# Block 0's fixed admission mask for the sparse heads: on-chip construction in place of a DRAM constant

A Trainium2 kernel in raw Bass, reviewed for correctness before it was run.

## The reference

~~~python
import jax, jax.numpy as jnp
from jax import lax
import numpy as np
D_MODEL = 2048
BATCH = 1
SEQ = 512
DEPTH = 2
DEC_BATCH = 1
DEC_SEQ = 64
PAST_LEN = 256
CHUNK = 64
D_MIX = D_MODEL
HEAD_DIM = 128
D_LRU = D_MIX // 2
LRU_BLOCKS = 8
LRU_BLOCK = D_LRU // LRU_BLOCKS
CONV_W = 4
LRU_C = 8.0
D_BAND = D_MIX // 4
N_BAND_HEADS = D_BAND // HEAD_DIM
BAND_PAST_CHUNKS = 8
BAND_PAST = BAND_PAST_CHUNKS * CHUNK
REL_CLIP = 256
D_DSA = D_MIX - D_LRU - D_BAND
N_DSA_HEADS = D_DSA // HEAD_DIM
N_IDX_HEADS = 16
IDX_DIM = 64
TOPK_MAX = 256
Q_BLOCK = 128
ROPE_THETA = 500000.0
ROPE_FRAC = 4
EPS = 1e-6
NEG = -1e30
SPLITS = (D_LRU, D_LRU, D_BAND, D_BAND, D_BAND, D_BAND, D_DSA, D_DSA, D_DSA, D_DSA,
          N_IDX_HEADS * IDX_DIM, IDX_DIM, N_IDX_HEADS)
D_IN = sum(SPLITS)
kernel_name = 'hybrid_streaming_encoder_step'
def rmsnorm(x, g):
    xf = x.astype(jnp.float32)
    y = xf * lax.rsqrt(jnp.mean(xf * xf, axis=-1, keepdims=True) + EPS)
    return (y * g.astype(jnp.float32)).astype(x.dtype)
def modulate(x, c, g, w_ada, b_ada):
    mod = jnp.dot(jax.nn.silu(c), w_ada) + b_ada
    shift, scale, gate = jnp.split(mod, 3, axis=-1)
    h = rmsnorm(x, g) * (1 + scale[:, None]) + shift[:, None]
    return h, gate[:, None]
def project(h, w_in):
    u = jnp.dot(h, w_in)
    return jnp.split(u, np.cumsum(SPLITS)[:-1].tolist(), axis=-1)
def split_heads(t, n):
    return t.reshape(t.shape[:-1] + (n, t.shape[-1] // n))
def rope_partial(x, pos):
    d = x.shape[-1]
    r = d // ROPE_FRAC
    half = r // 2
    inv = ROPE_THETA ** (-jnp.arange(half, dtype=jnp.float32) / half)
    ang = pos.astype(jnp.float32)[:, None] * inv[None]
    cos = jnp.cos(ang)[:, None, :]
    sin = jnp.sin(ang)[:, None, :]
    xr = x[..., :r].astype(jnp.float32)
    x1, x2 = xr[..., :half], xr[..., half:]
    rot = jnp.concatenate([x1 * cos - x2 * sin, x2 * cos + x1 * sin], axis=-1).astype(x.dtype)
    return jnp.concatenate([rot, x[..., r:]], axis=-1)
def causal_conv(xp, w, b):
    T = xp.shape[1] - (CONV_W - 1)
    acc = xp[:, 0:T] * w[0]
    for j in range(1, CONV_W):
        acc = acc + xp[:, j:j + T] * w[j]
    return acc + b
def rglru(x, h0, w_rg, b_rg, w_ig, b_ig, lam):
    B, T, _ = x.shape
    xb = x.reshape(B, T, LRU_BLOCKS, LRU_BLOCK)
    r = jax.nn.sigmoid(jnp.einsum('btgi,gij->btgj', xb, w_rg).reshape(B, T, D_LRU) + b_rg)
    i = jax.nn.sigmoid(jnp.einsum('btgi,gij->btgj', xb, w_ig).reshape(B, T, D_LRU) + b_ig)
    log_a = -LRU_C * r.astype(jnp.float32) * jax.nn.softplus(-lam.astype(jnp.float32))
    a = jnp.exp(log_a)
    u = jnp.sqrt(-jnp.expm1(2.0 * log_a)) * (i * x).astype(jnp.float32)
    u = u.at[:, 0].add(a[:, 0] * h0)
    def comb(l, rr):
        return (l[0] * rr[0], rr[0] * l[1] + rr[1])
    _, h = lax.associative_scan(comb, (a, u), axis=1)
    return h
def band_attn_prompt(q, k, v, rel_bias):
    B, S, H, D = q.shape
    NC = S // CHUNK
    P = BAND_PAST_CHUNKS
    KB = (P + 1) * CHUNK
    qc = q.reshape(B, NC, CHUNK, H, D)
    pad = ((0, 0), (P * CHUNK, 0), (0, 0), (0, 0))
    kp = jnp.pad(k, pad).reshape(B, NC + P, CHUNK, H, D)
    vp = jnp.pad(v, pad).reshape(B, NC + P, CHUNK, H, D)
    kb = jnp.concatenate([kp[:, j:j + NC] for j in range(P + 1)], axis=2)
    vb = jnp.concatenate([vp[:, j:j + NC] for j in range(P + 1)], axis=2)
    qi = jnp.arange(CHUNK)
    kj = jnp.arange(KB)
    rel = qi[:, None] + P * CHUNK - kj[None]
    bias = rel_bias[:, jnp.clip(rel, -REL_CLIP, REL_CLIP) + REL_CLIP].astype(jnp.float32)
    valid = (jnp.arange(NC)[:, None] - P) * CHUNK + kj[None] >= 0
    s = jnp.einsum('bnqhd,bnkhd->bnhqk', qc, kb).astype(jnp.float32) * HEAD_DIM ** -0.5 + bias
    s = jnp.where(valid[None, :, None, None, :], s, NEG)
    p = jax.nn.softmax(s, axis=-1).astype(v.dtype)
    return jnp.einsum('bnhqk,bnkhd->bnqhd', p, vb).reshape(B, S, H * D)
def band_attn_sample(q, k, v, rel_bias, q_pos, k_pos):
    B, T = q.shape[:2]
    rel = q_pos[:, None] - k_pos[None]
    bias = rel_bias[:, jnp.clip(rel, -REL_CLIP, REL_CLIP) + REL_CLIP].astype(jnp.float32)
    s = jnp.einsum('bqhd,bkhd->bhqk', q, k).astype(jnp.float32) * HEAD_DIM ** -0.5 + bias
    p = jax.nn.softmax(s, axis=-1).astype(v.dtype)
    return jnp.einsum('bhqk,bkhd->bqhd', p, v).reshape(B, T, -1)
def dsa_attend(q, qi, w, k, v, ki, q_pos, k_pos, topk):
    sc = jnp.einsum('thd,sd->ths', qi, ki).astype(jnp.float32) * IDX_DIM ** -0.5
    score = jnp.einsum('ths,th->ts', jax.nn.relu(sc), w.astype(jnp.float32))
    adm = (k_pos[None, :] // CHUNK) <= (q_pos[:, None] // CHUNK)
    score = jnp.where(adm, score, NEG)
    vals, idx = lax.top_k(score, topk)
    sel = vals > NEG * 0.5
    ks = k[idx]
    vs = v[idx]
    s = jnp.einsum('thd,tkhd->htk', q, ks).astype(jnp.float32) * HEAD_DIM ** -0.5
    s = jnp.where(sel[None], s, NEG)
    p = jax.nn.softmax(s, axis=-1).astype(v.dtype)
    return jnp.einsum('htk,tkhd->thd', p, vs)
def dsa_prompt(q, qi, w, k, v, ki, topk):
    B, S = q.shape[:2]
    nb = S // Q_BLOCK
    pos = jnp.arange(S)
    def to_blocks(a):
        return jnp.moveaxis(a.reshape((B, nb, Q_BLOCK) + a.shape[2:]), 1, 0)
    def one_block(args):
        qb, qib, wb, pb = args
        f = lambda qq, qqi, ww, kk, vv, kki: dsa_attend(qq, qqi, ww, kk, vv, kki, pb, pos, topk)
        return jax.vmap(f)(qb, qib, wb, k, v, ki)
    o = lax.map(one_block, (to_blocks(q), to_blocks(qi), to_blocks(w), pos.reshape(nb, Q_BLOCK)))
    return jnp.moveaxis(o, 0, 1).reshape(B, S, -1)
def dsa_sample(q, qi, w, k, v, ki, q_pos, k_pos, topk):
    o = lax.map(lambda a: dsa_attend(a[0], a[1], a[2], a[3], a[4], a[5], q_pos, k_pos, topk),
                (q, qi, w, k, v, ki))
    return o.reshape(q.shape[0], q.shape[1], -1)
def merge(oa, ob, oc, za, zb, zc, g_branch, w_out):
    ga = g_branch[:D_LRU]
    gb = g_branch[D_LRU:D_LRU + D_BAND]
    gc = g_branch[D_LRU + D_BAND:]
    y = jnp.concatenate([rmsnorm(oa, ga) * jax.nn.silu(za),
                         rmsnorm(ob, gb) * jax.nn.silu(zb),
                         rmsnorm(oc, gc) * jax.nn.silu(zc)], axis=-1)
    return jnp.dot(y, w_out)
def prompt_layer(x, c, lp):
    (g_n, w_a, b_a, w_i, cw, cb, wrg, brg, wig, big, lam, relb, gbr, w_o) = lp
    B, S, _ = x.shape
    pos = jnp.arange(S)
    h, gate = modulate(x, c, g_n, w_a, b_a)
    xa, za, qb, kb, vb, zb, qc, kc, vc, zc, qi, ki, wi = project(h, w_i)
    xpad = jnp.concatenate([jnp.zeros((B, CONV_W - 1, D_LRU), xa.dtype), xa], axis=1)
    hs = rglru(causal_conv(xpad, cw, cb), jnp.zeros((B, D_LRU), jnp.float32), wrg, brg, wig, big, lam)
    qb = split_heads(qb, N_BAND_HEADS)
    kb = split_heads(kb, N_BAND_HEADS)
    vb = split_heads(vb, N_BAND_HEADS)
    ob = band_attn_prompt(qb, kb, vb, relb)
    qc = rope_partial(split_heads(qc, N_DSA_HEADS), pos)
    kc = rope_partial(split_heads(kc, N_DSA_HEADS), pos)
    vc = split_heads(vc, N_DSA_HEADS)
    qi = rope_partial(split_heads(qi, N_IDX_HEADS), pos)
    ki = rope_partial(ki[:, :, None], pos)[:, :, 0]
    oc = dsa_prompt(qc, qi, wi * N_IDX_HEADS ** -0.5, kc, vc, ki, min(TOPK_MAX, S // 4))
    out = merge(hs.astype(x.dtype), ob, oc, za, zb, zc, gbr, w_o)
    nbr = min(BAND_PAST, S)
    new = (xpad[:, -(CONV_W - 1):], hs[:, -1], kb[:, -nbr:], vb[:, -nbr:], kc, vc, ki)
    return x + gate * out, new
def sample_layer(x, c, st, lp):
    (g_n, w_a, b_a, w_i, cw, cb, wrg, brg, wig, big, lam, relb, gbr, w_o) = lp
    conv_s, lru_s, bk, bv, dk, dv, dik = st
    B, T, _ = x.shape
    P = dk.shape[1]
    W = bk.shape[1]
    pos = P + jnp.arange(T)
    h, gate = modulate(x, c, g_n, w_a, b_a)
    xa, za, qb, kb, vb, zb, qc, kc, vc, zc, qi, ki, wi = project(h, w_i)
    xpad = jnp.concatenate([conv_s.astype(xa.dtype), xa], axis=1)
    hs = rglru(causal_conv(xpad, cw, cb), lru_s.astype(jnp.float32), wrg, brg, wig, big, lam)
    qb = split_heads(qb, N_BAND_HEADS)
    kb = split_heads(kb, N_BAND_HEADS)
    vb = split_heads(vb, N_BAND_HEADS)
    kb_all = jnp.concatenate([bk.astype(kb.dtype), kb], axis=1)
    vb_all = jnp.concatenate([bv.astype(vb.dtype), vb], axis=1)
    ob = band_attn_sample(qb, kb_all, vb_all, relb, pos, P - W + jnp.arange(W + T))
    qc = rope_partial(split_heads(qc, N_DSA_HEADS), pos)
    kc = rope_partial(split_heads(kc, N_DSA_HEADS), pos)
    vc = split_heads(vc, N_DSA_HEADS)
    qi = rope_partial(split_heads(qi, N_IDX_HEADS), pos)
    ki = rope_partial(ki[:, :, None], pos)[:, :, 0]
    L = P + T
    kc_all = jnp.concatenate([dk.astype(kc.dtype), kc], axis=1)
    vc_all = jnp.concatenate([dv.astype(vc.dtype), vc], axis=1)
    ki_all = jnp.concatenate([dik.astype(ki.dtype), ki], axis=1)
    oc = dsa_sample(qc, qi, wi * N_IDX_HEADS ** -0.5, kc_all, vc_all, ki_all, pos, jnp.arange(L),
                    min(TOPK_MAX, L // 4))
    out = merge(hs.astype(x.dtype), ob, oc, za, zb, zc, gbr, w_o)
    new = (xpad[:, -(CONV_W - 1):], hs[:, -1], kb, vb, kc, vc, ki)
    return x + gate * out, new
def setup_inputs(seed: int = 0) -> dict:
    key = jax.random.key(seed)
    ks = jax.random.split(key, 32)
    f32 = jnp.float32
    def nrm(k, shape, s):
        return jax.random.normal(k, shape, f32) * s
    band_rows = min(BAND_PAST, PAST_LEN)
    return {
        'x_prompt': nrm(ks[0], (BATCH, SEQ, D_MODEL), 1.0),
        'x_sample': nrm(ks[1], (DEC_BATCH, DEC_SEQ, D_MODEL), 1.0),
        'c_prompt': nrm(ks[2], (BATCH, D_MODEL), 1.0),
        'c_sample': nrm(ks[3], (DEC_BATCH, D_MODEL), 1.0),
        'state_conv': nrm(ks[4], (DEPTH, DEC_BATCH, CONV_W - 1, D_LRU), 1.0),
        'state_lru': nrm(ks[5], (DEPTH, DEC_BATCH, D_LRU), 0.5),
        'cache_band_k': nrm(ks[6], (DEPTH, DEC_BATCH, band_rows, N_BAND_HEADS, HEAD_DIM), 1.0),
        'cache_band_v': nrm(ks[7], (DEPTH, DEC_BATCH, band_rows, N_BAND_HEADS, HEAD_DIM), 1.0),
        'cache_dsa_k': nrm(ks[8], (DEPTH, DEC_BATCH, PAST_LEN, N_DSA_HEADS, HEAD_DIM), 1.0),
        'cache_dsa_v': nrm(ks[9], (DEPTH, DEC_BATCH, PAST_LEN, N_DSA_HEADS, HEAD_DIM), 1.0),
        'cache_dsa_idx_k': nrm(ks[10], (DEPTH, DEC_BATCH, PAST_LEN, IDX_DIM), 1.0),
        'g_norm': 1.0 + nrm(ks[11], (DEPTH, D_MODEL), 0.02),
        'w_ada': nrm(ks[12], (DEPTH, D_MODEL, 3 * D_MODEL), 0.5 * D_MODEL ** -0.5),
        'b_ada': nrm(ks[13], (DEPTH, 3 * D_MODEL), 0.02),
        'w_in': nrm(ks[14], (DEPTH, D_MODEL, D_IN), D_MODEL ** -0.5),
        'conv_w': nrm(ks[15], (DEPTH, CONV_W, D_LRU), CONV_W ** -0.5),
        'conv_b': nrm(ks[16], (DEPTH, D_LRU), 0.02),
        'w_rg': nrm(ks[17], (DEPTH, LRU_BLOCKS, LRU_BLOCK, LRU_BLOCK), LRU_BLOCK ** -0.5),
        'b_rg': nrm(ks[18], (DEPTH, D_LRU), 0.02),
        'w_ig': nrm(ks[19], (DEPTH, LRU_BLOCKS, LRU_BLOCK, LRU_BLOCK), LRU_BLOCK ** -0.5),
        'b_ig': nrm(ks[20], (DEPTH, D_LRU), 0.02),
        'lru_lambda': jax.random.uniform(ks[21], (DEPTH, D_LRU), f32, 4.3, 9.0),
        'rel_bias': nrm(ks[22], (DEPTH, N_BAND_HEADS, 2 * REL_CLIP + 1), 0.5),
        'g_branch': 1.0 + nrm(ks[23], (DEPTH, D_MIX), 0.02),
        'w_out': nrm(ks[24], (DEPTH, D_MIX, D_MODEL), D_MIX ** -0.5),
        'g_final': 1.0 + nrm(ks[25], (D_MODEL,), 0.02),
    }
def reference(x_prompt, x_sample, c_prompt, c_sample, state_conv, state_lru, cache_band_k, cache_band_v,
              cache_dsa_k, cache_dsa_v, cache_dsa_idx_k, g_norm, w_ada, b_ada, w_in, conv_w, conv_b,
              w_rg, b_rg, w_ig, b_ig, lru_lambda, rel_bias, g_branch, w_out, g_final):
    xp = x_prompt
    xs = x_sample
    p_new = []
    s_new = []
    for l in range(DEPTH):
        lp = (g_norm[l], w_ada[l], b_ada[l], w_in[l], conv_w[l], conv_b[l], w_rg[l], b_rg[l],
              w_ig[l], b_ig[l], lru_lambda[l], rel_bias[l], g_branch[l], w_out[l])
        xp, pn = prompt_layer(xp, c_prompt, lp)
        st = (state_conv[l], state_lru[l], cache_band_k[l], cache_band_v[l],
              cache_dsa_k[l], cache_dsa_v[l], cache_dsa_idx_k[l])
        xs, sn = sample_layer(xs, c_sample, st, lp)
        p_new.append(pn)
        s_new.append(sn)
    y_prompt = rmsnorm(xp, g_final)
    y_sample = rmsnorm(xs, g_final)
    p_conv, p_lru, p_band_k, p_band_v, p_dsa_k, p_dsa_v, p_dsa_idx_k = [
        jnp.stack([t[j] for t in p_new], axis=0) for j in range(7)]
    s_conv, s_lru, s_band_k, s_band_v, s_dsa_k, s_dsa_v, s_dsa_idx_k = [
        jnp.stack([t[j] for t in s_new], axis=0) for j in range(7)]
    return (y_prompt, y_sample, p_conv, p_lru, p_band_k, p_band_v, p_dsa_k, p_dsa_v, p_dsa_idx_k,
            s_conv, s_lru, s_band_k, s_band_v, s_dsa_k, s_dsa_v, s_dsa_idx_k)
_drawn_inputs = setup_inputs
def setup_inputs(seed=0):
    import zlib
    import numpy as np
    out = dict(_drawn_inputs(seed))
    spreads = {}
    factors = {'b_rg': 8.0, 'b_ig': 7.882, 'g_branch': 6.601, 'g_final': 2.725}
    for name, (base, spread) in spreads.items():
        noise = np.random.default_rng([zlib.crc32(name.encode()), seed]).standard_normal(out[name].shape)
        drawn = base * np.exp(spread * noise) if base else spread * noise
        out[name] = __import__('jax').numpy.asarray(drawn.astype(out[name].dtype))
    for name, factor in factors.items():
        out[name] = (out[name] * factor).astype(out[name].dtype)
    return out
~~~

## The kernel before

This version passed the check below.

Parts that the change does not touch are left out, as marked.

~~~python
from contextlib import ExitStack
import concourse.bass as bass
import numpy as np
from concourse import mybir
F32 = mybir.dt.float32
F32R = mybir.dt.float32r
BF16 = mybir.dt.bfloat16
ALU = mybir.AluOpType
ACT = mybir.ActivationFunctionType
AX = mybir.AxisListType
P = 128
D_MODEL, SEQ, DEC, PAST, DEPTH = 2048, 512, 64, 256, 2
KT = D_MODEL // P
T = SEQ + DEC
HALF = T // 2
D_LRU, HEADS, HD = 1024, 4, 128
G = D_LRU // P
IDX_HEADS, IDX_DIM, TOPK, TOPK_S = 16, 64, 128, 80
CHUNK, CONV_W, EPS, NEG, TAKEN = 64, 4, 1e-6, -1e30, -3e38
REL = 256
D_IN = 7248
SCALE = float(HD) ** -0.5
IDX_SCALE = float(IDX_DIM) ** -0.5 * float(IDX_HEADS) ** -0.5
ROPE_THETA = 500000.0
KI = 0
QI = 1
LRU = QI + 8
HEAD = LRU + 2 * G
OUT = HEAD + 8 * 4
TILES = OUT + KT
RING = 4
KC = 4
CHUNKS = TILES * 4
USES = ((TILES + 1) // 2, TILES // 2)
COL_KI = 7168
COLS = {"qi": 6144, "xa": 0, "za": 1024}
ADA = 3 * KT
NEW_K = SEQ + PAST
KEYS = NEW_K + DEC
NS = PAST + DEC
W = SEQ + 3 + DEC + 1
S0 = SEQ + 3
WH = W // 2
ACC = {1: 0, 2: 256, 3: 640, 4: 1152}
SEL = {0: 0, 1: 128, 2: 384, 3: 768, 4: 1280}
NK = {0: 128, 1: 256, 2: 384, 3: 512, 4: NS}
NQ = {0: P, 1: P, 2: P, 3: P, 4: DEC}
# ... lines 48 to 52 left out
def build(nc, inp, out, scratch):
    with ExitStack() as ctx:
        def sb(name, shape, dt=F32):
            return ctx.enter_context(nc.sbuf_tensor(name, shape, dt))
        started = []
        start = {}
        def sem(name, at=0):
            start[name] = at
            s = ctx.enter_context(nc.semaphore(name))
# ... lines 62 to 75 left out
        acc = sb("acc", [P, 1472])
        selm = sb("selm", [P, 1600], BF16)
        kw_tok = sb("kw_tok", [P, 5, 80])
        ci = sb("ci", [P, 2, IDX_DIM])
# ... lines 80 to 85 left out
        ident = sb("ident", [P, P])
        ones = sb("ones", [P, P])
        swap_i = sb("swap_i", [P, P])
        swap_d = sb("swap_d", [32, 32])
# ... lines 90 to 132 left out
        proj = [ctx.enter_context(nc.psum_tensor(f"proj{b}", [P, 2, 512], F32)) for b in range(2)]
        misc = ctx.enter_context(nc.psum_tensor("misc", [P, 4, 512], F32))
# ... lines 135 to 138 left out
        x_in = [sem(f"x_in{s}") for s in range(4)]
        xt_made = sem("xt_made")
        xt_read = sem("xt_read")
        x_kept = sem("x_kept")
        x_whole = sem("x_whole")
        c_row_made = sem("c_row_made")
        c_ready = sem("c_ready")
        vec_in = sem("vec_in")
        vec_made = sem("vec_made")
        vec_ready = sem("vec_ready")
        ada_in = [sem(f"ada_in{s}") for s in range(4)]
        ada_used = sem("ada_used")
        mod_ready = sem("mod_ready")
        ss_made = sem("ss_made")
        ms_ready = sem("ms_ready")
        r_ready = sem("r_ready")
        norm_x = sem("norm_x")
        pad_ready = sem("pad_ready")
        h_split = sem("h_split")
        h_ready = sem("h_ready")
        raw_in = [sem(f"raw_in{s}") for s in range(RING)]
        hi_ready = sem("hi_ready")
        lo_ready = sem("lo_ready", RING)
        chunks_used = sem("chunks_used", RING)
        bank_free = [sem(f"bank_free{b}", 1) for b in range(2)]
        evac = sem("evac")
        swapped = sem("swapped")
        roped = sem("roped")
        rope_in = sem("rope_in")
        ci_in = sem("ci_in")
        ki_ready = sem("ki_ready")
        s_made = sem("s_made")
        s_read = sem("s_read", 1)
        idx_made = sem("idx_made", 1)
        idx_read = sem("idx_read", 1)
        relu_made = sem("relu_made")
        relu_used = sem("relu_used", 1)
        sel_ready = sem("sel_ready")
        t_made = sem("t_made", 1)
        t_read = sem("t_read", 1)
        exp_made = sem("exp_made")
        y_neg = sem("y_neg", 1)
        p_ready = sem("p_ready")
        o_made = sem("o_made", 1)
        o_read_a = sem("o_read_a", 1)
        o_read_v = sem("o_read_v", 1)
        zs_ready = sem("zs_ready", 1)
        gate_w_in = sem("gate_w_in")
        conv_ready = sem("conv_ready", 1)
        gates_made = sem("gates_made", 1)
        gates_read = sem("gates_read", 1)
        root_made = sem("root_made")
        hs_ready = sem("hs_ready", 1)
        hs_sq = sem("hs_sq")
        sq_made = sem("sq_made")
        sq_used = sem("sq_used", 1)
        bias_in = sem("bias_in")
        bias_ready = sem("bias_ready")
        ck_in = sem("ck_in")
        cv_in = sem("cv_in")
        ki_out = sem("ki_out", 16)
        tok_out = sem("tok_out", 16)
        sqc_ready = sem("sqc_ready")
        stat_ready = sem("stat_ready")
        stat_out = sem("stat_out", 16)
        old_in = [sem(f"old_in{s}") for s in range(4)]
        rel_rows = sem("rel_rows")
        rel_out = sem("rel_out")
        lam_exp = sem("lam_exp")
        x_new = sem("x_new")
        yn_made = sem("yn_made")
        yt_made = sem("yt_made")
        yt_read = sem("yt_read")
        y_out = [sem(f"y_out{s}") for s in range(2)]
        ticks = sem("ticks")
        def hold(eng, s, value):
            eng.wait_ge(s, value + start[s.name])
            eng.sem_inc(ticks, 1)
        def chunk_no(l, t, c):
            return l * CHUNKS + t * 4 + c
        def tile_made(eng, l, t):
            hold(eng, chunks_used, chunk_no(l, t, 4))
        block = ctx.enter_context(nc.Block())
        def wide(ps, n=HALF):
            return ps[:, :, 0:n]
        def halves(ap):
            return ap.rearrange("p (a n) -> p a n", a=2)
        def q_cols(b):
            return slice(b * P, b * P + NQ[b])
        def key_cols(b):
            return slice(0, NK[b]) if b < 4 else slice(SEQ, KEYS)
        PARTS = ((0, SEQ, 0), (SEQ, T, 1))
        T_EV = 3 + 8 * 8
        SQ_U = 32
        TOK = 32 * 16
        CONSTS = 9
        @block.sync
        def _(sp):
            for s, n in started:
                sp.sem_inc(s, n)
            for dst, src in (
                (ident[:, :], inp["ident"]), (swap_i[:, :], inp["swap_i"]), (swap_d[:, :], inp["swap_d"]),
                (selm[:, 0:P], inp["causal"]), (ones[:, :], inp["ones"]),
                (vrow[0:16, 0, :], inp["c_prompt"].rearrange("a (r p) -> (a r) p", p=P)),
                (vrow[16:32, 0, :], inp["c_sample"].rearrange("a (r p) -> (a r) p", p=P)),
                (vrow[32:48, 0, :], inp["g_final"].rearrange("(r p) -> r p", p=P)),
                (lbf[0:8, 0:384], inp["rel_bias"].rearrange("l h n -> (l h) n")[:, 129:513]),
            ):
                sp.dma_start(dst, src).then_inc(const_in, 16)
            for b in range(5):
                if b == 4:
                    sp.wait_ge(xt_read, 4)
                src = inp["x_prompt"][0, b * P:(b + 1) * P, :] if b < 4 else inp["x_sample"][0]
                sp.dma_start(x_row[0:src.shape[0], b % 4, :], src).then_inc(x_in[b % 4], 16)
            sp.wait_ge(rel_rows, 1)
            sp.dma_start(scratch["rows"], lbf[0:8, 0:640]).then_inc(rel_out, 16)
            sp.wait_ge(rel_out, 16)
            sp.dma_start(scratch["windows"], bass.AP(scratch["rows"].tensor, 0, [[640, 8], [1, P], [1, 512]]))\
                .then_inc(rel_out, 16)
            sp.wait_ge(rel_out, 32)
            sp.dma_start(scratch["windows"][:, 0:CHUNK, 0:CHUNK], inp["blocked"]).then_inc(rel_out, 16)
            sp.wait_ge(x_whole, 1)
            sp.dma_start(scratch["x_keep"][0], xy[:, :, :]).then_inc(x_kept, 16)
            sp.wait_ge(rel_out, 48)
            with sp.Fori(0, DEPTH) as l:
                hold(sp, vec_made, l + 1)
                hold(sp, x_whole, l + 1)
                for n, (name, row, rows) in enumerate((
                    ("b_ada", V1["b_ada"], ADA), ("g_norm", V1["g_norm"], KT),
                    ("conv_w", V1["conv_w"], 4 * G), ("conv_b", V1["conv_b"], G),
                    ("b_rg", V1["b_rg"], G), ("b_ig", V1["b_ig"], G), ("lru_lambda", V1["lam"], G),
                    ("g_branch", V2["g_branch"], KT), ("state_lru", V2["state_lru"], G),
                    ("state_conv", V2["state_conv"], 3 * G),
                )):
                    src = inp[name][l]
                    src = {1: lambda a: a.rearrange("(r p) -> r p", p=P),
                           2: lambda a: a.rearrange("a (r p) -> (a r) p", p=P),
                           3: lambda a: a.rearrange("a b (r p) -> (a b r) p", p=P)}[len(src.shape)](src)
                    sp.dma_start(vrow[row:row + rows, int(n > 6), :], src).then_inc(vec_in, 16)
                hold(sp, tok_out, l * TOK)
                w_ada = inp["w_ada"][l].rearrange("(k p) n -> p k n", p=P)
                for s in range(4):
                    sp.dma_start(ada_w[:, s], w_ada[:, :, s * P:(s + 1) * P]).then_inc(ada_in[s], 16)
                with sp.Fori(1, ADA // 4) as j:
                    for s in range(4):
                        hold(sp, ada_used, l * ADA + j * 4 + (s - 3))
                        sp.dma_start(ada_w[:, s], w_ada[:, :, bass.ds(j * 512 + s * P, P)])\
                            .then_inc(ada_in[s], 16)
                sp.dma_start(rope[:, :, :], inp["rope_i"]).then_inc(rope_in, 16)
                sp.dma_start(ci[:, :, :], inp["cache_dsa_idx_k"][l, 0].rearrange("(b p) n -> p b n", p=P))\
                    .then_inc(ci_in, 16)
                w_in = inp["w_in"][l].rearrange("(k p) n -> p k n", p=P)
                w_out = inp["w_out"][l].rearrange("(k p) n -> p k n", p=P)
                def load(w, t, col, width=P):
                    for c in range(4):
                        hold(sp, lo_ready, chunk_no(l, t, c) + 1 - RING)
                        sp.dma_start(raw[:, c, :, 0:width],
                                     w[:, c * KC:(c + 1) * KC, bass.ds(col, width)]).then_inc(raw_in[c], 16)
                load(w_in, KI, COL_KI, 80)
                with sp.Fori(0, 8) as q:
                    load(w_in, QI + q, COLS["qi"] + q * P)
                with sp.Fori(0, G) as g:
                    load(w_in, LRU + 2 * g, COLS["xa"] + g * P)
                    hold(sp, gates_made, l * G + g)
                    sp.dma_start(w_rg[:, :], inp["w_rg"][l, g]).then_inc(gate_w_in, 16)
                    sp.dma_start(w_ig[:, :], inp["w_ig"][l, g]).then_inc(gate_w_in, 16)
                    load(w_in, LRU + 1 + 2 * g, COLS["za"] + g * P)
                def load_head_extras(h, values):
                    kind = "band" if h < HEADS else "dsa"
                    if values:
                        hold(sp, o_made, (l * 8 + h) * 5)
                    else:
                        hold(sp, y_neg, (l * 8 + h) * 5)
                        if h < HEADS:
                            sp.dma_start(bias, scratch["windows"][l * HEADS + h]).then_inc(bias_in, 16)
                    src = inp[f"cache_{kind}_{'v' if values else 'k'}"][l, 0, :, h % HEADS, :]
                    sp.dma_start(cv if values else ck, src.rearrange("(b p) n -> p b n", p=P))\
                        .then_inc(cv_in if values else ck_in, 16)
                for h in range(8):
                    load(w_in, HEAD + 4 * h, head_col(h, 0))
                    if h > 0:
                        load_head_extras(h - 1, False)
                    if h == HEADS - 1:
                        sp.dma_start(rope[0:32, :, :], inp["rope_d"]).then_inc(rope_in, 16)
                    load(w_in, HEAD + 4 * h + 1, head_col(h, 1))
                    load(w_in, HEAD + 4 * h + 2, head_col(h, 2))
                    if h > 0:
                        load_head_extras(h - 1, True)
                    load(w_in, HEAD + 4 * h + 3, head_col(h, 3))
                load_head_extras(7, False)
                load(w_out, OUT, 0)
                load_head_extras(7, True)
                hold(sp, o_made, (l + 1) * 40)
                for s in range(4):
                    sp.dma_start(x_old[s], scratch["x_keep"][l, :, s]).then_inc(old_in[s], 16)
                for j in range(1, 4):
                    load(w_out, OUT + j, j * P)
                with sp.Fori(1, 4) as jj:
# ... lines 337 to 364 left out
        def _(pe):
            pe.wait_ge(const_in, CONSTS * 16)
            pe.transpose(proj[0][:, 0, 0:48], vrow[0:48, 0, :], ident[0:48, 0:48]).then_inc(vec_made, 1)
            for b in range(5):
# ... lines 369 to 379 left out
            def sum_squares(ps, src):
                for half in range(2):
                    m = pe.matmul(ps[:, half, 0:HALF], ones[:, :], src[:, half * HALF:(half + 1) * HALF],
                                  start=True, stop=True)
                m.then_inc(ss_made, 1)
# ... lines 385 to 787 left out
                        give("k", out[f"s_{kind}_k"][l, 0, :, h % HEADS, :], k_tok[0:DEC, 4, :])
                        give("v", out[f"s_{kind}_v"][l, 0, :, h % HEADS, :], v_tok[0:DEC, 4, :])
                    elif s == 5:
                        take_turned(2, 5)
                        exp(4)
                    elif s == 6:
                        take_turned(3, 6)
                    elif s == 7:
                        take_turned(4, 7)
                        hold(act, o_read_v, l * 16 + 2 * h + 1)
                        hold(act, sq_used, KT + l * SQ_U + G + h)
                        act.activation(sq[:, 0:SEQ], o_ps[:, 0:SEQ], ACT.Square).then_inc(o_read_a, 1)
                    elif s == 8:
                        hold(act, o_read_v, l * 16 + 2 * h + 2)
                        act.activation(sq[:, SEQ:T], o_ps[:, 0:DEC], ACT.Square)
                        act.drain().then_inc(o_read_a, 1)
                        act.drain().then_inc(sq_made, 1)
                def take_head(h, part):
                    t = HEAD + 4 * h + part
                    b = t % 2
                    if part == 3:
                        take_gate_path(t, b, G + h)
                        return
                    tile_made(act, l, t)
                    if part == 2 and h > 0:
                        hold(act, t_made, l * T_EV + 3 + 8 * (h - 1) + 5)
                    if part == 1:
                        pairs = [(k_t[h % 2][:, 0:HALF], proj[b][:, 0, 0:HALF]),
                                 (k_t[h % 2][:, HALF:SEQ], proj[b][:, 1, 0:SEQ - HALF]),
                                 (k_t[h % 2][:, NEW_K:KEYS], proj[b][:, 1, SEQ - HALF:HALF])]
                    else:
                        pairs = [(halves(q_t[h % 2] if part == 0 else v_t), wide(proj[b]))]
                    take(t, b, pairs, h < HEADS or part == 2)
                for h in range(9):
                    for s in range(8):
                        t = HEAD + 4 * h + s // 2
                        if h < 8:
                            upper(t + 1, (0, 1) if s % 2 == 0 else (2, 3))
                            if s % 2:
                                take_head(h, s // 2)
                        if h == 0 and s == 0:
                            gates(G - 1)
                        if h == 0 and s == 4:
                            square_states(G - 1)
                        if h > 1 and s == 0:
                            head_side(h - 2, 8)
                        if h > 0:
                            head_side(h - 1, s)
                        elif s == 6:
                            hold(act, stat_out, l * 64)
                            t_take(2, [(stat_r[:, :], t_ps[0:64, 0:P])])
                            for n, name in enumerate(("p_conv", "p_lru", "s_conv", "s_lru")):
                                rows = slice((0, 24, 32, 56)[n], (24, 32, 56, 64)[n])
                                dst = out[name][l]
                                dst = dst.rearrange("a (g p) -> (a g) p", p=P) if n % 2 else \
                                    dst.rearrange("a j (g p) -> (a j g) p", p=P)
                                act.dma_start(dst, stat_r[rows, :]).then_inc(stat_out, 16)
                        if h == 8 and s in (0, 3):
                            root(r_b[s // 3], 1 + s // 3)
                head_side(7, 8)
                root(r_b[2], 3)
                tile_made(act, l, OUT - 1)
                for j in range(KT):
                    hold(act, norm_x, l * 2 * KT + KT + j + 1)
                    act.activation(act_hi[:, j, :], xy[:, j, :], ACT.Copy).then_inc(h_split, 1)
                def out_tile(j, last=False):
                    if not last:
                        upper(OUT + 1 + j, range(4))
                    square(KT + l * SQ_U + KT + j, xy[:, j, :] if isinstance(j, int)
                           else xy[:, bass.ds(j, 1), :].rearrange("p a n -> p (a n)"),
                           x_new, l * KT + j + 1)
                    act.dma_start(scratch["x_keep"][l + 1, :, j], xy[:, j, :] if isinstance(j, int)
                                  else xy[:, bass.ds(j, 1), :].rearrange("p a n -> p (a n)"))\
                        .then_inc(x_kept, 16)
                with act.Fori(0, KT - 1) as j:
                    out_tile(j)
                out_tile(KT - 1, True)
            act.wait_ge(ms_ready, DEPTH * 4 + 1)
            act.activation(r_x, r_x, ACT.Sqrt).then_inc(r_ready, 1)
            for b in range(5):
                n = P if b < 4 else DEC
                if b > 1:
                    act.wait_ge(y_out[b % 2], 16 * (b // 2))
                for k4 in range(4):
                    e = 4 * b + k4
                    act.wait_ge(yt_made, e + 1)
                    act.activation(y_row[b % 2][0:n, 512 * k4:512 * k4 + 512], misc[0:n, e % 4, :], ACT.Copy)\
                        .then_inc(yt_read, 1)
        @block.vector
        def _(dve):
            def tt(o, a, b, op):
                return dve.tensor_tensor(o, a, b, op)
            def stt(o, a, s, b, op0, op1):
                return dve.scalar_tensor_tensor(out=o, in0=a, scalar=s, in1=b, op0=op0, op1=op1)
            dve.memset(sqx, 0.0)
            dve.wait_ge(const_in, CONSTS * 16)
            for n in range(2):
                dve.tensor_scalar(lbf[0:8, 384 + n * P:384 + (n + 1) * P], ones[0:8, :], lbf[0:8, 383:384],
                                  None, ALU.mult)
            dve.drain().then_inc(rel_rows, 1)
            dve.wait_ge(vec_made, 1)
            dve.tensor_copy(vec0[:, :], proj[0][:, 0, 0:48]).then_inc(c_row_made, 1)
            dve.wait_ge(c_row_made, 2)
            for a in range(2):
                c = slice(KT * a, KT * a + KT)
                stt(sc[:, :, a], sq[:, c], 1.0, vec0[:, c], ALU.add, ALU.mult)
            dve.drain()
            dve.tensor_scalar(sc[:, :, :], sc[:, :, :], 0.5, None, ALU.mult).then_inc(c_ready, 1)
            for b in range(5):
                n = P if b < 4 else DEC
                for k4 in range(4):
                    e = 4 * b + k4
                    dve.wait_ge(xt_made, e + 1)
                    dve.tensor_copy(xy[:, 4 * k4:4 * k4 + 4, b * P:b * P + n],
                                    misc[:, e % 4, :].rearrange("p (k n) -> p k n", k=4)[:, :, 0:n])\
                        .then_inc(xt_read, 1)
            def add_squares(dst, u):
                hold(dve, sq_made, u + 1)
                tt(dst, dst, sq[:, :], ALU.add)
                dve.drain().then_inc(sq_used, 1)
            for k in range(KT):
                add_squares(sqx, k)
            dve.drain().then_inc(x_whole, 1)
            def mean_square(ps, dst, n, value):
                hold(dve, ss_made, value)
                dve.tensor_scalar(halves(dst), wide(ps), 1.0 / n, EPS, ALU.mult, ALU.add)
                dve.drain()
                dve.reciprocal(dst, dst)
                dve.drain().then_inc(ms_ready, 1)
            with dve.Fori(0, DEPTH) as l:
                hold(dve, vec_made, l + 2)
                dve.tensor_copy(vec1[:, :], t_ps[:, 0:P])
                dve.tensor_copy(vec2[:, :], o_ps[:, 0:48])
                dve.drain().then_inc(vec_ready, 1)
                dve.tensor_scalar(hg[:, :], vec2[:, 0:KT], 0.5, None, ALU.mult)
                dve.tensor_scalar(hb[:, :, :], vec1[:, V1["b_rg"]:V1["lam"]]
                                  .rearrange("p (a g) -> p a g", a=2), 0.5, None, ALU.mult)
                mean_square(proj[0], r_x, D_MODEL, l * 4 + 1)
                e_, z_, z2, p_, m_ = (sp_[:, n, :] for n in range(5))
                hold(dve, lam_exp, l + 1)
                dve.tensor_scalar(z_, e_, 2.0, None, ALU.add)
                dve.tensor_scalar(m_, vec1[:, V1["lam"]:], -1.0, 0.0, ALU.mult, ALU.max)
                dve.drain()
                dve.reciprocal(z_, z_)
                dve.drain()
                tt(z_, z_, e_, ALU.mult)
                dve.drain()
                tt(z2, z_, z_, ALU.mult)
                dve.drain()
                dve.tensor_scalar(p_, z2, 1.0 / 17, 1.0 / 15, ALU.mult, ALU.add)
                dve.drain()
                for n in (13, 11, 9, 7, 5, 3, 1):
                    tt(p_, p_, z2, ALU.mult)
                    dve.drain()
                    dve.tensor_scalar(p_, p_, 1.0 / n, None, ALU.add)
                    dve.drain()
                stt(p_, z_, 2.0, p_, ALU.mult, ALU.mult)
                dve.drain()
                tt(p_, p_, m_, ALU.add)
                dve.drain()
                dve.tensor_scalar(sp_[:, 4, :], p_, 2.0, None, ALU.mult)
                dve.tensor_scalar(sp_[:, 5, :], p_, -4.0, None, ALU.mult)
                hold(dve, ada_used, (l + 1) * ADA)
                made = s_ps[0][:, 0:2 * ADA].rearrange("p (j a) -> p j a", a=2)
                for a in range(2):
                    tt(mod[:, :, a], made[:, :, a], vec1[:, 0:ADA], ALU.add)
                dve.drain()
                for a in range(2):
                    stt(mod[:, KT:2 * KT, a], mod[:, KT:2 * KT, a], 1.0,
                        vec1[:, V1["g_norm"]:V1["g_norm"] + KT], ALU.add, ALU.mult)
                dve.drain().then_inc(mod_ready, 1)
                def lower(k, src, base):
                    hold(dve, h_split, l * 2 * KT + base + k + 1)
                    tt(act_lo[:, k, :], src, act_hi[:, k, :].bitcast(F32), ALU.subtract)\
                        .then_inc(h_ready, 1)
                hold(dve, x_kept, 16 + l * KT * 16)
                hold(dve, r_ready, l * 4 + 1)
                for k in range(KT + 1):
                    if k < KT:
                        tt(xy[:, k, :], xy[:, k, :], r_x, ALU.mult).then_inc(norm_x, 1)
                    if k > 0:
                        lower(k - 1, h_f[(k - 1) % 2], 0)
                dve.drain()
                dve.memset(lb[0][:, 0:3], 0.0)
                dve.memset(lb[0][:, S0 + 3 + DEC:W + 4], 0.0)
                dve.memset(lb[0][:, S0:S0 + 3], 0.0)
                dve.drain().then_inc(pad_ready, 1)
                dve.memset(sqb[:, :, :], 0.0)
                dve.memset(acc[:, :], 0.0)
                def rotate(n, raw_parts, rot, b, table):
                    hold(dve, swapped, l * 17 + n + 1)
# ... lines 979 to 1014 left out
                for b in (1, 2, 3):
                    end = ACC[b] + NK[b]
                    dve.memset(acc[0:CHUNK, end - CHUNK:end], NEG)
                dve.drain()
                def best(blocks, rows):
# ... lines 1020 to 1084 left out
                def head_side(h, s):
                    def logits(b):
# ... lines 1087 to 1089 left out
                        if h >= HEADS:
                            mask = selm[0:NQ[b], SEL[b]:SEL[b] + NK[b]]
                        elif b < 4:
                            mask = bias[:, 0:NK[b]][:, ::-1]
                        else:
                            mask = bias[0:DEC, CHUNK:CHUNK + NS][:, ::-1]
                        x = s_sb[b % 2][0:NQ[b], 0:NK[b]]
                        stt(x, s_ps[b % 2][0:NQ[b], 0:NK[b]], -SCALE, mask, ALU.mult, ALU.subtract)
# ... lines 1098 to 1127 left out
                for h in range(9):
                    for s in range(8):
# ... lines 1130 to 1133 left out
                        if h == 0 and s == 3:
                            for _ in range(TOPK_S // 8):
                                best((4,), DEC)
                            for b in (1, 2, 3, 4):
                                dve.tensor_scalar(selm[0:NQ[b], SEL[b]:SEL[b] + NK[b]],
                                                  acc[0:NQ[b], ACC[b]:ACC[b] + NK[b]],
                                                  0.5 * TAKEN, NEG, ALU.is_gt, ALU.mult)
                            dve.drain()
                        if HEADS <= h < 8 and s in (2, 4):
                            part = s // 2 - 1
                            x = (q_t if part == 0 else k_t)[h % 2][0:32]
                            parts = [(x, 0, T)] if part == 0 else \
                                [(x[:, 0:SEQ], 0, SEQ), (x[:, NEW_K:KEYS], SEQ, T)]
                            hold(dve, rope_in, (2 * l + 2) * 16)
                            rotate(9 + 2 * (h - HEADS) + part, parts, d_rot[0:32, 0:T], (t - 1) % 2, 1)
                            for y, a, z in parts:
                                tt(y, y, d_rot[0:32, a:z], ALU.add)
                            dve.drain().then_inc(roped, 1)
                        if h > 1 and s == 0:
                            head_side(h - 2, 8)
                        if h > 0:
                            head_side(h - 1, s)
                        if h < 8 and s == 7:
                            gate_path(t, t % 2, xy[:, G + h, :])
                        if h == 8 and s in (0, 3):
                            mean_square(proj[1 - s // 3], r_b[s // 3], (D_LRU, D_LRU // 2)[s // 3],
                                        l * 4 + 2 + s // 3)
                head_side(7, 8)
                dve.drain().then_inc(sqc_ready, 1)
                dve.memset(sqx, 0.0)
                mean_square(misc[:, 0:2], r_b[2], D_LRU // 2, l * 4 + 4)
                for j in range(KT + 1):
                    if j < KT:
                        n = 0 if j < G else 1 if j < G + HEADS else 2
                        if j in (0, G, G + HEADS):
                            hold(dve, r_ready, l * 4 + 2 + n)
                        tt(xy[:, j, :], xy[:, j, :], r_b[n], ALU.mult).then_inc(norm_x, 1)
                    if j > 0:
                        lower(j - 1, xy[:, j - 1, :], KT)
                def out_tile(j, jj, s):
                    b = (OUT + s) % 2
                    tile_made(dve, l, OUT + j)
                    hold(dve, old_in[s], (l * 4 + jj + 1) * 16)
                    x = tile(xy, j)
                    for half, a, z, w in ((0, 0, HALF, 0), (1, HALF, SEQ, 0), (1, SEQ, T, 1)):
                        gate = mod[:, bass.ds(2 * KT + j, 1), w:w + 1].rearrange("p a n -> p (a n)")
                        stt(x[:, a:z], proj[b][:, half, a - half * HALF:z - half * HALF], gate,
                            x_old[s][:, a:z], ALU.mult, ALU.add)
                    dve.drain().then_inc(bank_free[b], 1)
                    dve.drain().then_inc(x_new, 1)
                    add_squares(sqx, KT + l * SQ_U + KT + j)
                with dve.Fori(0, 4) as jj:
                    for s in range(4):
                        out_tile(4 * jj + s, jj, s)
                dve.drain().then_inc(x_whole, 1)
            mean_square(proj[0], r_x, D_MODEL, DEPTH * 4 + 1)
            dve.wait_ge(x_kept, 16 + DEPTH * KT * 16)
            dve.wait_ge(r_ready, DEPTH * 4 + 1)
            for k in range(KT):
                stt(xy[:, k, :], xy[:, k, :], vec0[:, 32 + k:33 + k], r_x, ALU.mult, ALU.mult)\
                    .then_inc(yn_made, 1)
_INS = ["x_prompt", "x_sample", "c_prompt", "c_sample", "state_conv", "state_lru", "cache_band_k",
        "cache_band_v", "cache_dsa_k", "cache_dsa_v", "cache_dsa_idx_k", "g_norm", "w_ada", "b_ada",
        "w_in", "conv_w", "conv_b", "w_rg", "b_rg", "w_ig", "b_ig", "lru_lambda", "rel_bias",
        "g_branch", "w_out", "g_final"]
_OUTS = {
    "y_prompt": (1, SEQ, D_MODEL), "y_sample": (1, DEC, D_MODEL),
    "p_conv": (DEPTH, 1, CONV_W - 1, D_LRU), "p_lru": (DEPTH, 1, D_LRU),
    "p_band_k": (DEPTH, 1, SEQ, HEADS, HD), "p_band_v": (DEPTH, 1, SEQ, HEADS, HD),
    "p_dsa_k": (DEPTH, 1, SEQ, HEADS, HD), "p_dsa_v": (DEPTH, 1, SEQ, HEADS, HD),
    "p_dsa_idx_k": (DEPTH, 1, SEQ, IDX_DIM),
    "s_conv": (DEPTH, 1, CONV_W - 1, D_LRU), "s_lru": (DEPTH, 1, D_LRU),
    "s_band_k": (DEPTH, 1, DEC, HEADS, HD), "s_band_v": (DEPTH, 1, DEC, HEADS, HD),
    "s_dsa_k": (DEPTH, 1, DEC, HEADS, HD), "s_dsa_v": (DEPTH, 1, DEC, HEADS, HD),
    "s_dsa_idx_k": (DEPTH, 1, DEC, IDX_DIM),
}
def _rotary(rows, group, width):
    pos = np.concatenate([np.arange(SEQ), PAST + np.arange(DEC)]).astype(np.float32)
    half = width // 2
    inv = np.float32(ROPE_THETA) ** (-np.arange(half, dtype=np.float32) / np.float32(half))
    ang = pos[None] * inv[:, None].astype(np.float32)
    table = np.zeros((rows, 2, T), np.float32)
    table[:, 0] = 1
    for r in range(0, rows, group):
        table[r:r + half, 0] = table[r + half:r + width, 0] = np.cos(ang)
        table[r:r + half, 1] = -np.sin(ang)
        table[r + half:r + width, 1] = np.sin(ang)
    return table
def _swaps(rows, group, width):
    m = np.zeros((rows, rows), np.float32)
    for r in range(0, rows, group):
        for n in range(width):
            m[r + n, r + (n + width // 2) % width] = 1
    return m
def _constants():
    import ml_dtypes
    causal = np.zeros((P, P), np.float32)
    causal[0:CHUNK, CHUNK:] = NEG
    return {
        "ident": np.eye(P, dtype=np.float32), "ones": np.ones((P, P), np.float32),
        "swap_i": _swaps(P, 64, 16), "swap_d": _swaps(32, 32, 32),
        "causal": causal.astype(ml_dtypes.bfloat16), "blocked": np.full((8, CHUNK, CHUNK), NEG, np.float32),
        "rope_i": _rotary(P, 64, 16), "rope_d": _rotary(32, 32, 32),
    }
def kernel(**inputs):
    import concourse.bacc as bacc
    from concourse.bass_utils import run_bass_kernel_spmd
    nc = bacc.Bacc("TRN2", target_bir_lowering=False, num_devices=1)
    arrays, ins, outs = {}, {}, {}
    for name in _INS:
        arrays[f"in_{name}"] = np.ascontiguousarray(inputs[name])
    for name, a in _constants().items():
        arrays[f"in_{name}"] = a
    for name, a in arrays.items():
        ins[name[3:]] = nc.dram_tensor(name, a.shape, mybir.dt.from_np(a.dtype), kind="ExternalInput").ap()
    for name, shape in _OUTS.items():
        outs[name] = nc.dram_tensor(f"out_{name}", shape, F32, kind="ExternalOutput").ap()
    scratch = {
        "rows": nc.dram_tensor("rel_rows", (8, 640), F32, kind="Internal").ap(),
        "windows": nc.dram_tensor("rel_windows", (8, P, 512), F32, kind="Internal").ap(),
        "x_keep": nc.dram_tensor("x_keep", (DEPTH + 1, P, KT, T), F32, kind="Internal").ap(),
    }
    build(nc, ins, outs, scratch)
    r = run_bass_kernel_spmd(nc, [arrays], core_ids=[0])
    return tuple(r.results[0][f"out_{name}"] for name in _OUTS)
~~~

## The change

The first prompt block of the sparse heads has only 128 keys and selects all the admissible ones, so its mask is a fixed pattern: zero everywhere, except that the first 64 queries may not see the last 64 keys. The change builds this pattern in `selm[:, 0:P]` with two memsets on the Vector engine at the start of the kernel. The DRAM input `causal`, its host-side construction and its startup DMA go away, and the count of constant loads falls by one.

~~~diff
--- before.py
+++ after.py
@@ -230,16 +230,16 @@
         PARTS = ((0, SEQ, 0), (SEQ, T, 1))
         T_EV = 3 + 8 * 8
         SQ_U = 32
         TOK = 32 * 16
-        CONSTS = 9
+        CONSTS = 8
         @block.sync
         def _(sp):
             for s, n in started:
                 sp.sem_inc(s, n)
             for dst, src in (
                 (ident[:, :], inp["ident"]), (swap_i[:, :], inp["swap_i"]), (swap_d[:, :], inp["swap_d"]),
-                (selm[:, 0:P], inp["causal"]), (ones[:, :], inp["ones"]),
+                (ones[:, :], inp["ones"]),
                 (vrow[0:16, 0, :], inp["c_prompt"].rearrange("a (r p) -> (a r) p", p=P)),
                 (vrow[16:32, 0, :], inp["c_sample"].rearrange("a (r p) -> (a r) p", p=P)),
                 (vrow[32:48, 0, :], inp["g_final"].rearrange("(r p) -> r p", p=P)),
                 (lbf[0:8, 0:384], inp["rel_bias"].rearrange("l h n -> (l h) n")[:, 129:513]),
@@ -879,8 +879,11 @@
                 return dve.tensor_tensor(o, a, b, op)
             def stt(o, a, s, b, op0, op1):
                 return dve.scalar_tensor_tensor(out=o, in0=a, scalar=s, in1=b, op0=op0, op1=op1)
             dve.memset(sqx, 0.0)
+            dve.memset(selm[:, 0:P], 0.0)
+            dve.drain()
+            dve.memset(selm[0:CHUNK, CHUNK:P], NEG)
             dve.wait_ge(const_in, CONSTS * 16)
             for n in range(2):
                 dve.tensor_scalar(lbf[0:8, 384 + n * P:384 + (n + 1) * P], ones[0:8, :], lbf[0:8, 383:384],
                                   None, ALU.mult)
@@ -1225,15 +1228,12 @@
         for n in range(width):
             m[r + n, r + (n + width // 2) % width] = 1
     return m
 def _constants():
-    import ml_dtypes
-    causal = np.zeros((P, P), np.float32)
-    causal[0:CHUNK, CHUNK:] = NEG
     return {
         "ident": np.eye(P, dtype=np.float32), "ones": np.ones((P, P), np.float32),
         "swap_i": _swaps(P, 64, 16), "swap_d": _swaps(32, 32, 32),
-        "causal": causal.astype(ml_dtypes.bfloat16), "blocked": np.full((8, CHUNK, CHUNK), NEG, np.float32),
+        "blocked": np.full((8, CHUNK, CHUNK), NEG, np.float32),
         "rope_i": _rotary(P, 64, 16), "rope_d": _rotary(32, 32, 32),
     }
 def kernel(**inputs):
     import concourse.bacc as bacc
~~~

## The check

The check is the build for the chip, then a run in the instruction-level simulator with its race detector on. The run must end, and the outputs must be finite and agree with the reference within bounds. The ways it can end:

A. it passes
B. a data race: two accesses to the same memory (SBUF, PSUM or DRAM) that nothing orders, a PSUM bank conflict among them
C. a semaphore race: a wait that different increments can meet, or an increment or clear that is not ordered with a wait and can change what the wait sees
D. deadlock or hang: instructions wait on each other for ever, whether the build finds the cycle, the simulator stops, or the run times out
E. NaN or inf turns up in an output or on the way
F. wrong values: finite, but they differ from the reference by more than the check allows
G. a read of memory that was never written or still holds another tile's data, or an access out of bounds
H. the build refuses the kernel: no space, an operand or instruction that the hardware rules do not allow, or a check of the builder such as low-precision accumulation
I. the chip stops the program with an error

## The review, before the run

**Startup semaphore.** The old tuple on the sync queue held nine transfers: `ident`, `swap_i`, `swap_d`, `selm`, `ones`, three into `vrow`, and one into `lbf`. Without `selm` there are eight, each with `.then_inc(const_in, 16)`, so the total is 128. `CONSTS = 8` makes both visible waits, `pe.wait_ge(const_in, CONSTS * 16)` and the one on `dve`, ask for 128. That is the full total, so no wait can be met by a subset of the loads and none asks for more than arrives. A literal 144 in an omitted part would hang. Both visible waits use the name, so this is unlikely.

**Who writes `selm[:, 0:P]`.** The only writers are now the two memsets, both on the Vector engine, before the layer loop. The per-layer writes go to `selm[0:NQ[b], SEL[b]:SEL[b] + NK[b]]` for `b in (1, 2, 3, 4)`. `SEL[1]` is 128, so columns 0 to 127 survive both trips of `dve.Fori(0, DEPTH)`. The previous version also wrote this region once and relied on it for both layers, so no alias overwrites it later.

**Order of the two memsets.** They overlap on partitions 0 to 63, columns 64 to 127. The `dve.drain()` between them orders the second write after the first. The earlier `dve.memset(sqx, 0.0)` touches a different buffer.

**Order of the second memset and its readers.** No drain follows it directly. The Trainium skill's VectorE page warns that issue order on the engine does not make a read-after-write safe. Here `dve.drain().then_inc(rel_rows, 1)` follows after the `const_in` wait and two `tensor_scalar` instructions. The first reader is `mask = selm[...]` in `logits(b)` with `h >= HEADS`, far inside the layer loop and past dozens of further drains. That reader is also on the Vector engine. If an omitted reader sits on another engine, it would depend on layer work that the Vector engine signals after these drains.

**Removed DMA.** Nothing else in the visible code reads `inp["causal"]`. The dictionary entry, the array and the function-local `ml_dtypes` import go together, and `_INS` never listed the name. A leftover use in an omitted part would be a build-time key error.

**Shape and sense.** The host code set `causal[0:CHUNK, CHUNK:] = NEG` on a 128 by 128 array. The new code sets rows 0:64, columns 64:128. `NQ[0]` and `NK[0]` are both 128, so the read covers exactly the initialised area. Dynamic blocks write `NEG` where a key was not taken, so the sign convention in `stt(x, ..., -SCALE, mask, ALU.mult, ALU.subtract)` is the same for block 0. Rows 64 to 127 see all 128 keys, which matches chunk admission.

**Dtype and numerics.** `selm` is BF16. The value -1e30 is well within bf16 range and finite. A difference in rounding between the memset and the host cast would not matter, because a blocked logit near 1e30 in magnitude still exponentiates to zero. The unblocked value is exactly 0.

**Operand rules.** Both memsets start at partition 0, lie in SBUF and have unit step. The second starts at byte 128 of the row, aligned to its element. A non-zero bf16 memset has no visible precedent in this kernel, though fp32 memsets of `NEG` into `acc` already work.

**Early timing.** The memsets run before any wait. No visible DMA or engine instruction writes `selm` at startup now. Issuing them early cannot block another engine, as they wait on nothing.

The place that deserves the least trust is the bf16 `dve.memset(selm[0:CHUNK, CHUNK:P], NEG)`: its constant conversion, and the drain it borrows from the `lbf` code. Both hold up.

Chances: A 95%, B 1%, C 0.5%, D 0.8%, E 0.5%, F 0.8%, G 0.4%, H 0.8%, I 0.2%.

Forecast: A

## The result

The version passed the check.

## Which parts matter

Each of these was run through the same check:

- the change without its part at lines 234 to 234 (from `CONSTS = 9`) of the kernel before: deadlocked ("DeadlockException: Deadlock detected! / simulate(): machine quiescent with 43 timeline(s) still parked — deadlock: /   core 0 I-12861: parked on SemWait { wait: SyncWait { sync_type: semaphore, id: 100, ant_name: Some("const_in"), wait_mode: sem_ge_imm, wait_value: Some(144), wait_reg: None }, receive_overhead_ns: 7 }")
- the change without its part at lines 883 to 883 (from `dve.wait_ge(const_in, CONSTS * 16)`) of the kernel before: read memory that it had not written, or went out of bounds ("RuntimeError: Attempt to read data for sbuf tensor selm (id: 18) accessed memory that's uninitialized")

## Why

The change moves one 128 by 128 mask from a DRAM load to two Vector-engine memsets. Three things must agree: the count of startup loads, the initialisation of `selm[:, 0:P]`, and the pattern written there.

**The count.** The tuple on the sync queue now holds eight transfers, each followed by `.then_inc(const_in, 16)`, so `const_in` reaches 128. `CONSTS = 8` makes `pe.wait_ge(const_in, CONSTS * 16)` and the Vector engine's wait ask for exactly that.

The run that kept `CONSTS = 9` decides this point. It deadlocked with `wait_value: Some(144)` on `const_in`. In code order, the eight loads are the first transfers issued on the sync queue and bring 128. The waits on the tensor and Vector engines come at or near the head of their own programs, and the missing 16 has no source. The message names one parked instruction without its engine.

A value of 7 would be the opposite slip. A wait for 112 could pass before the last load had landed, as the Trainium skill's DMA page says an intermediate count does not tell which bytes are there. Not run.

**The initialisation.** With the DMA gone, the two memsets are the only visible writers of columns 0 to 127. The later write `selm[0:NQ[b], SEL[b]:SEL[b] + NK[b]]` runs for `b in (1, 2, 3, 4)` and starts at `SEL[1]` = 128.

The run without the memsets decides this too. It stopped with "Attempt to read data for sbuf tensor selm (id: 18) accessed memory that's uninitialized". It also shows that the region is really read and that nothing else fills it in time. The message gives no columns or instruction; the visible reader that fits is `mask = selm[0:NQ[b], SEL[b]:SEL[b] + NK[b]]` at `b` = 0 with `h >= HEADS`.

**The order.** The two memsets overlap in rows 0 to 63, columns 64 to 127, and the second must land last. `dve.drain()` stands between them. The second memset has no drain of its own, but `dve.drain().then_inc(rel_rows, 1)` comes after it, and many more drains precede the reader on the same engine. Reversing the memsets would have erased the blocked quarter. Dropping the middle drain would have left two overlapping writes ordered by issue alone. Neither was run.

**The pattern.** The old host code wrote `causal[0:CHUNK, CHUNK:] = NEG`. The new code writes `selm[0:CHUNK, CHUNK:P]`, the same rows and columns. Exchanging the two index ranges would have hidden early keys from later queries and left finite but wrong attention. Not run.

**Both layers.** The mask is built once, before `dve.Fori(0, DEPTH)`. No visible write reaches its columns inside the loop, so the second trip reads the same values. The old version also loaded it once.

The evidence does not settle whether the middle drain is needed, nor how much slack the unaccompanied second memset has. It also does not show the exact bf16 value that the memset stores for `NEG`, only that the outputs stayed within bounds.

## On a chip

The pass leaves open which bf16 bit pattern a memset of `NEG` stores on the chip, and nothing shown settles this. The order of the two overlapping memsets rests on the `dve.drain()` in the code; no chip run is shown.

## The review in hindsight

The review was right, and two of its steps decided it. It counted the tuple down to eight transfers and set 128 against `CONSTS = 8`. It then named the memsets as the only writers of `selm[:, 0:P]`, with the per-layer writes starting at column 128. The two runs with a part left out failed at exactly these places.

Its remark "A literal 144 in an omitted part would hang" matches the first of those runs, where a wait for 144 parked for ever.

It also handled the missing drain after the second memset properly: it followed the code forward to the drain before `rel_rows` and to the reader far inside the loop. The place it trusted least, the bf16 memset of `NEG`, did not affect the outcome. The weakest step was the remark about a possible reader on another engine, which it could only argue in general.

## What to carry to other kernels

When a constant load is replaced by on-chip writes, recount every increment on its shared completion semaphore and change the waits with it; one load too few for the wait deadlocks the kernel. Check that the new writes cover all that the readers touch, since leaving them out here ended in an uninitialised read. Where a static region shares a buffer with regions rewritten each trip, compare the column ranges before moving its initialisation.
